# A change to a kernel

A Trainium2 kernel in Tile for eight cores. Each change is traced through the code before it is run; then its result is given, and at the end why.

## The inputs

From the reference program:

~~~python
D_MODEL = 1024
BATCH = 1
SEQ = 1024
DEPTH = 1
CTX_LEN = 256
GRID_W = 64
N_HEADS = 16
N_KV_HEADS = 4
HEAD_DIM = 64
Q_GROUP = N_HEADS // N_KV_HEADS
WINDOW = 128
BLOCK = 128
N_FOURIER_GROUPS = 4
FOURIER_GROUP_DIM = 128
FOURIER_WIDTH = N_FOURIER_GROUPS * FOURIER_GROUP_DIM
D_FF = 2816
ROPE_BASE = 10000.0
AXIS_ROT_DIM = HEAD_DIM // 2
N_MOD = 9
RMS_EPS = 1e-6
NEG_INF = -1e30
ATTN_Q_W = N_HEADS * HEAD_DIM
ATTN_KV_W = N_KV_HEADS * HEAD_DIM
Q_OFF = 0
K_OFF = Q_OFF + ATTN_Q_W
V_OFF = K_OFF + ATTN_KV_W
U_OFF = V_OFF + ATTN_KV_W
GA_OFF = U_OFF + FOURIER_WIDTH
GF_OFF = GA_OFF + D_MODEL
D_IN = GF_OFF + D_MODEL
kernel_name = "hybrid_dit_window_gqa_fnet_macaron"
_drawn_inputs = setup_float32
def setup_float32(seed: int = 0) -> dict:
    key = jax.random.key(0)
    ks = jax.random.split(key, 24)
    f32 = jnp.float32
    def dense(k, shape, fan_in, gain=1.0):
        return jax.random.normal(k, shape, f32) * (gain * fan_in ** -0.5)
    def gain_vec(k, shape):
        return 1.0 + 0.05 * jax.random.normal(k, shape, f32)
    return {
        "x": jax.random.normal(ks[0], (BATCH, SEQ, D_MODEL), f32),
        "c": jax.random.normal(ks[1], (BATCH, D_MODEL), f32),
        "ctx": jax.random.normal(ks[2], (BATCH, CTX_LEN, D_MODEL), f32),
        "c_ctx": jax.random.normal(ks[3], (D_MODEL,), f32),
        "w_ada": dense(ks[4], (DEPTH, D_MODEL, N_MOD * D_MODEL), D_MODEL, 0.5),
        "b_ada": 0.02 * jax.random.normal(ks[5], (DEPTH, N_MOD * D_MODEL), f32),
        "g_ffn1": gain_vec(ks[6], (DEPTH, D_MODEL)),
        "w_ffn1_in": dense(ks[7], (DEPTH, D_MODEL, 2 * D_FF), D_MODEL),
        "w_ffn1_out": dense(ks[8], (DEPTH, D_FF, D_MODEL), D_FF),
        "g_mix": gain_vec(ks[9], (DEPTH, D_MODEL)),
        "w_in": dense(ks[10], (DEPTH, D_MODEL, D_IN), D_MODEL),
        "attn_sink": 0.5 * jax.random.normal(ks[11], (DEPTH, N_HEADS), f32),
        "w_attn_branch": dense(ks[12], (DEPTH, ATTN_Q_W, D_MODEL), ATTN_Q_W),
        "w_fourier_branch": dense(ks[13], (DEPTH, FOURIER_WIDTH, D_MODEL), FOURIER_WIDTH),
        "w_out": dense(ks[14], (DEPTH, D_MODEL, D_MODEL), D_MODEL),
        "g_ffn2": gain_vec(ks[15], (DEPTH, D_MODEL)),
        "w_ffn2_in": dense(ks[16], (DEPTH, D_MODEL, 2 * D_FF), D_MODEL),
        "w_ffn2_out": dense(ks[17], (DEPTH, D_FF, D_MODEL), D_FF),
        "g_final": gain_vec(ks[18], (D_MODEL,)),
    }
def setup_float32(seed=0):
    import zlib
    import numpy as np
    out = dict(_drawn_inputs(seed))
    spreads = {}
    factors = {'ctx': 4.984,
     'b_ada': 3.753,
     'g_ffn1': 7.214,
     'g_mix': 8.0,
     'attn_sink': 8.0,
     'g_ffn2': 7.734}
    for name, (base, spread) in spreads.items():
        noise = np.random.default_rng([zlib.crc32(name.encode()), seed]).standard_normal(out[name].shape)
        drawn = base * np.exp(spread * noise) if base else spread * noise
        out[name] = __import__('jax').numpy.asarray(drawn.astype(out[name].dtype))
    for name, factor in factors.items():
        out[name] = (out[name] * factor).astype(out[name].dtype)
    return out
def setup_inputs():
    return {k: jnp.asarray(v).astype(jnp.bfloat16) for k, v in setup_float32(0).items()}
~~~

## The kernel

This version passes the check below. Parts that the changes do not touch are left out, as marked.

~~~python
import numpy as np
import ml_dtypes
import concourse.bass as bass
import concourse.tile as tile
from concourse import mybir
from concourse.libnrt import PhysicalAddress, get_dma_mask_from_physical, logical_to_physical_core_id
F32 = mybir.dt.float32
BF = mybir.dt.bfloat16
ACT = mybir.ActivationFunctionType
ALU = mybir.AluOpType
AX = mybir.AxisListType
EIGHT = ("core_a", "core_b", "hbm")
FOUR = ("core_a", "core_b")
NK = 8
FF = 1408
NFT = 11
SEQ = 1024
LAT = 256
CTX = 64
TOK = LAT + CTX
EPS = 1e-6
def _phys(arm, logical):
    return PhysicalAddress.from_phys(logical_to_physical_core_id(logical, arm.node_id_4 & 1, trn_type="TRN2"))
def _mask(arm, logical):
    return get_dma_mask_from_physical(arm.pa.phys, _phys(arm, logical).phys)
def _mask_of(arm, src, dst):
    return bin(get_dma_mask_from_physical(_phys(arm, src).phys, _phys(arm, dst).phys)).count("1")
# ... lines 28 to 58 left out
    scale = 1.0 / np.sqrt(128.0 * SEQ)
# ... lines 60 to 83 left out
def kernel(tc: tile.TileContext, ins: dict, outs: list) -> None:
    nc = tc.nc
    out = outs[0]
    PS = nc.SBUF_PARTITION_STRIDE_BYTES
    C = {k: nc.inline_tensor(v, name="cst_" + k) for k, v in _constants().items()}
    pid = nc.sync.partition_id()
    hpid = pid % 2
    vpid = nc.vector.partition_id()
    vh = vpid % 2
    vj = vpid // 2
    gpid = nc.gpsimd.partition_id()
    w1in, w2in, win = ins["w_ffn1_in"][0], ins["w_ffn2_in"][0], ins["w_in"][0]
    def kp(ap):
        return ap.rearrange("(k p) f -> p k f", p=128)
    with (
        tc.sbuf_pool(name="cst", bufs=1) as cp,
        tc.sbuf_pool(name="wts", bufs=1) as wp,
        tc.sbuf_pool(name="act", bufs=1) as ap_,
        tc.sbuf_pool(name="wrk", bufs=2) as wk,
        tc.psum_pool(name="psb", bufs=2) as pb,
        tc.psum_pool(name="pss", bufs=3) as pq,
        tc.psum_pool(name="pso", bufs=1) as pp_,
        tc.manual_schedule(engines={mybir.EngineType.PE}),
    ):
        n_uid = [0]
        def T(pool, shape, dt, name, **kw):
            n_uid[0] += 1
            return pool.tile(shape, dt, name=f"{name}_{n_uid[0]}", tag=kw.pop("tag", name), **kw)
        def sm():
            return T(pq, [128, 512], F32, "sm")
        def smb():
            return T(pq, [128, 512], BF, "smb", tag="sm")
        def big():
            return T(pb, [128, 2, 512], F32, "big")
        SEG = [(0, 128), (128, TOK)]
        r_m1 = T(cp, [128, 8 * 32], F32, "r_m1")
        r_m2 = T(cp, [128, 8 * 112], F32, "r_m2")
        r_y1 = [[T(ap_, [128, 4 * (b - a)], BF, f"r_y1_{a}_{c}") for c in range(2)] for a, b in SEG]
        r_kv = T(ap_, [128, 2560], BF, "r_kv")
        r_u = T(ap_, [128, 2048], BF, "r_u")
# ... lines 124 to 127 left out
        r_o = T(ap_, [128, 8 * 1024], BF, "r_o")
        shared = [r_m1, r_m2, *r_y1[0], *r_y1[1], r_kv, r_u, r_f, *r_a, *r_y2[0], *r_y2[1], r_y3, r_o]
        ident = T(cp, [128, 128], BF, "ident")
        nc.scalar.dma_start(ident[:], C["ident"][:])
# ... lines 132 to 144 left out
        GRP = [2, 3, 3, 3]
        def guard(dst, src):
            nc.vector.tensor_copy(dst[0:1], src[0:1])
        def load_in(w, name, tiles, g0, g1):
            for i in range(g0, g1):
                nf, f0 = GRP[i], sum(GRP[:i])
                t = T(wp, [128, NK, 2, nf * 128], BF, f"{name}{i}", tag=f"wfi{i}")
                if i == 1 and name == "w1i":
                    for sd in range(2):
                        guard(t[:, 0, sd, 0:1], mod[:, 0, 0:1])
                for sd in range(2):
                    nc.sync.dma_start(
                        t[:, :, sd, :], kp(w)[:, :, bass.ds(hpid * FF + (sd * 2 * FF + f0 * 128), nf * 128)]
                    )
                tiles.append(t)
        def load_out(w, name):
            v = w.rearrange("(f p) d -> p f d", p=128)
            ta = T(wp, [128, 6, 1024], BF, name + "a", tag="wfoa")
            nc.sync.dma_start(ta[:], v[:, 0:6, :])
            tb = T(wp, [128, 5, 1024], BF, name + "b", tag="wfob")
            nc.sync.dma_start(tb[:], v[:, 6:11, :])
            return [ta[:, f, :] if f < 6 else tb[:, f - 6, :] for f in range(NFT)]
        w1t = []
# ... lines 168 to 176 left out
        with tc.collective(replica_groups=[list(range(8))], shared_outs=[t[:] for t in shared], sems=20) as cc:
            sem_i = [0]
            def nsem():
                sem_i[0] += 1
                return cc.sems[sem_i[0] - 1]
            POOL = [mybir.EngineType.Pool]
            def send_all(dst, src):
                s = nsem()
                inc = cc.remote_dma_broadcast_einops(
                    dst[:].rearrange("p (r e) -> p r e", r=8), src[:], remote_sem=s, repeat="R p e -> S p R e"
                )
                cc.wait_inc(s, inc, acquire=[dst[:]])
            def send_pair(moves):
                sems = [nsem() for _ in moves]
                for arm in tc.SwitchCoreId(POOL, n=128):
                    pa = arm.pa
                    peer = PhysicalAddress.from_phys(pa.phys ^ 1)
                    for (dst, src), s in zip(moves, sems):
                        cc.remote_dma(dst, src, remote_sem=s, pid=peer.pnc, routing_id=peer.rid, dma_engine_mask=0xFFFF)
                for (dst, src), s in zip(moves, sems):
                    cc.wait_inc(s, 16, acquire=[dst])
# ... lines 198 to 225 left out
            mod = T(cp, [128, 72, 2], F32, "mod")
            def ada_mm(mps, t0, a, b):
                for t in range(a, b):
                    w = wada[t // 18]
                    nc.tensor.matmul(mps[:, 4 * (t - t0) : 4 * (t - t0) + 4], w[:, (t % 18) * 128 : (t % 18) * 128 + 128], silc[:], start=True, stop=True)
            def ada_send(mps, t0, t1, recv, nm):
                n = 2 * (t1 - t0)
                ms = T(cp, [128, n], F32, nm)
                nc.vector.tensor_reduce(
                    out=ms[:].rearrange("p (t s) -> p t s", s=2), in_=mps[:, 0 : 2 * n].rearrange("p (t l s) -> p t s l", l=2, s=2), axis=AX.X, op=ALU.add
                )
                send_all(recv, ms)
            def ada_recv(t0, t1, recv):
                nc.vector.tensor_reduce(
                    out=mod[:, t0:t1, :].rearrange("p t s -> p (t s)"), in_=recv[:].rearrange("p (r e) -> p e r", r=8), axis=AX.X, op=ALU.add
                )
                nc.vector.tensor_tensor(
                    out=mod[:, t0:t1, :], in0=mod[:, t0:t1, :], in1=vec[:, t0:t1].unsqueeze(2).broadcast_to([128, t1 - t0, 2]), op=ALU.add
                )
            def gscale(idx, g, nm):
                gs = T(cp, [128, 8, 2], F32, nm)
                nc.vector.scalar_tensor_tensor(
                    out=gs[:], in0=mod[:, 8 * idx : 8 * idx + 8, :], scalar=1.0,
                    in1=vec[:, 72 + 8 * g : 80 + 8 * g].unsqueeze(2).broadcast_to([128, 8, 2]), op0=ALU.add, op1=ALU.mult,
                )
                return gs
            def gate(idx, nm):
                t = T(cp, [128, 8, 2], F32, nm)
                nc.vector.tensor_scalar(t[:], mod[:, 8 * idx : 8 * idx + 8, :], 0.5, None, ALU.mult)
                return t
            hT = T(ap_, [128, NK, TOK], BF, "hT")
            xT = T(ap_, [128, NK, TOK], F32, "xT")
            def rstd(o_, ms):
                nc.scalar.activation(o_, ms, ACT.Ln, bias=epsc[:])
                nc.scalar.activation(o_, o_, ACT.Exp, scale=-0.5)
            def squares(st, xs, d, n):
                m = xs.shape[1]
                sq = T(wk, [128, 1280], BF, "sq")
                sv = sq[:, 0 : m * n].rearrange("p (e n) -> p e n", e=m)
                nc.scalar.activation(sv, xs, ACT.Square)
                for e in range(m):
                    nc.tensor.matmul(st[:, 0:n], mean[:], sv[:, e, :], start=d + e == 0, stop=d + e == NK - 1)
            def apply_norm(st, x, gs, sh, hout, a, b):
                n = b - a
                rs = T(wk, [128, TOK], F32, "rsb", bufs=1)
                rstd(rs[:, 0:n], st[:, 0:n])
                la, lb = min(a, LAT), min(b, LAT)
                for k in range(NK):
                    t = T(wk, [128, TOK], F32, "tn", bufs=4)
                    nc.vector.tensor_tensor(out=t[:, 0:n], in0=x[:, k, a:b], in1=rs[:, 0:n], op=ALU.mult)
                    nc.scalar.activation(hout[:, k, la:lb], t[:, 0 : lb - a], ACT.Identity, bias=sh[:, k, 0:1], scale=gs[:, k, 0:1])
                    if b > LAT:
                        nc.vector.tensor_scalar(hout[:, k, LAT:b], t[:, LAT - a : n], gs[:, k, 1:2], sh[:, k, 1:2], ALU.mult, ALU.add)
            st = T(pp_, [128, 512], F32, "po")
            mps = None
            for k in range(NK):
                tr = smb()
                for b in range(3):
                    n = 128 if b < 2 else 64
                    nc.tensor.transpose(tr[:, b * 128 : b * 128 + n], xt[:n, b, k * 128 : k * 128 + 128], ident[:n, :n])
                nc.vector.tensor_copy(xT[:, k, :], tr[:, 0:TOK])
                if k == 1:
                    mps = T(pb, [128, 2, 512], F32, "big")
                    ada_mm(mps[:, 0, :], 0, 0, 16)
                    ada_send(mps[:, 0, :], 0, 16, r_m1, "ms1")
                if k % 2 and k > 1:
                    squares(st, xT[:, k - 3 : k - 1, :], k - 3, TOK)
            squares(st, xT[:, 6:8, :], 6, TOK)
            vps = smb()
            nc.tensor.transpose(vps[:, 0:96], rows[0:96, :], ident[0:96, 0:96])
            nc.vector.tensor_copy(vec[:], vps[:, 0:96])
            ada_recv(0, 16, r_m1)
            gs1 = gscale(1, 0, "gs1")
            apply_norm(st, xT, gs1, mod[:, 0:8, :], hT, 0, TOK)
            load_in(w1in, "w1i", w1t, 1, 4)
            nc.sync.dma_start(wada[1][:], wada_r[:, 2304:4608])
            w1o = load_out(ins["w_ffn1_out"][0], "w1o")
            nc.sync.dma_start(wada[2][:], wada_r[:, 4608:6912])
            nc.sync.dma_start(wada[3][:], wada_r[:, 6912:9216])
            wm = [T(wp, [128, NK, n], BF, f"wm{i}", tag=f"wfi{i}") for i, n in enumerate((512, 768, 768))]
            pieces = [(0, 0, 1536, 256, 256), (0, 256, 1024, 128, 128), (0, 384, 1280, 128, 128)]
            pieces += [(1, 128 * t + 64 * g, 256 * g + 64 * t, 64, 512) for g in range(2) for t in range(4)]
            pieces += [(1, 512, 2048, 256, 512), (2, 0, 2304, 256, 512), (2, 256, 3072, 512, 512)]
            for i, dst, src, n, hs in pieces:
                nc.sync.dma_start(wm[i][:, :, dst : dst + n], kp(win)[:, :, bass.ds(hpid * hs + src, n)])
            def wcol(k, col, n=128):
                i = 0 if col < 512 else 1 if col < 1280 else 2
                o = col - (0, 512, 1280)[i]
                return wm[i][:, k, o : o + n]
            rot = T(cp, [128, 128], BF, "rot")
            nc.sync.dma_start(rot[:], C["rot"][:])
            cs = T(cp, [128, 2, LAT], F32, "cs")
            nc.sync.dma_start(cs[:], C["cs"][bass.ds(pid * 128, 128), :].rearrange("p (c n) -> p c n", c=2))
            dftd = T(cp, [128, 256], BF, "dftd")
            nc.sync.dma_start(dftd[:], C["dftd"][:])
            madd = T(cp, [128, 2, 640], BF, "madd")
            nc.sync.dma_start(madd[:], C["madd"][bass.ds(pid * 128, 128), :].rearrange("p (b n) -> p b n", b=2))
            sink = T(cp, [128, 8], BF, "sink")
            nc.sync.dma_start(sink[:], ins["attn_sink"][0:1, :].broadcast_to([128, 8]))
            waf = T(wp, [128, 12, 512], BF, "waf", tag="wfi3")
            wat = waf[:, 0:8, :]
            wft = waf[:, 8:12, :]
            wa_r = ins["w_attn_branch"][0]
            for o in range(2):
                for g in range(2):
                    base = (hpid * 512 if o == 0 else (1 - hpid) * 512) + g * 256
                    nc.sync.dma_start(
                        wat[64 * g : 64 * g + 64, 4 * o : 4 * o + 4, :],
                        wa_r[bass.ds(base, 256), :].rearrange("(t d) c -> d t c", d=64),
                    )
            wf_r = ins["w_fourier_branch"][0]
            for o in range(2):
                base = hpid * 256 if o == 0 else (1 - hpid) * 256
                nc.sync.dma_start(wft[:, 2 * o : 2 * o + 2, :], wf_r[bass.ds(base, 256), :].rearrange("(t p) c -> p t c", p=128))
            gfin = T(cp, [128, 1024], BF, "gfin")
            nc.sync.dma_start(gfin[:], ins["g_final"][:].rearrange("(o d) -> o d", o=1).broadcast_to([128, 1024]))
            def gemm1(wt, h, a, b, put, between):
                n = b - a
                def mm(ps, gi, i, sd, k):
                    nc.tensor.matmul(ps[:, sd, 0:n], wt[gi][:, k, sd, i * 128 : i * 128 + 128], h[:, k, a:b], start=k == 0, stop=k == NK - 1)
                def post(ps, f):
                    sl = T(wk, [128, TOK], F32, "sl", tag="tn", bufs=4)
                    nc.scalar.activation(sl[:, 0:n], ps[:, 0, 0:n], ACT.Silu)
                    nc.vector.tensor_tensor(out=put(f), in0=sl[:, 0:n], in1=ps[:, 1, 0:n], op=ALU.mult)
                two = [big(), big()]
                for k in range(NK):
                    for i in range(2):
                        for sd in range(2):
                            mm(two[i], 0, i, sd, k)
                for i in range(2):
                    post(two[i], i)
                f = 2
                for gi in range(1, 4):
                    for i in range(GRP[gi]):
                        between(f)
                        ps = big()
                        for sd in range(2):
                            for k in range(NK):
                                mm(ps, gi, i, sd, k)
                        post(ps, f)
                        f += 1
            a1 = T(ap_, [128, NFT, TOK], BF, "a1", tag="G2")
            mp2 = sm()
            def rest_of_ada(f):
                if f == 3:
                    ada_mm(mp2, 16, 16, 36)
                if f == 6:
                    ada_mm(mp2, 16, 36, 54)
                if f == 8:
                    ada_mm(mp2, 16, 54, 72)
                    ada_send(mp2, 16, 72, r_m2, "ms2")
            gemm1(w1t, hT, 0, TOK, lambda f: a1[:, f, :], rest_of_ada)
            nc.scalar.activation(tiny[:], epsc[:], ACT.Exp)
            ada_recv(16, 72, r_m2)
            gt1 = gate(2, "gt1")
            gs2 = gscale(4, 1, "gs2")
            gt2 = gate(5, "gt2")
            gs3 = gscale(7, 2, "gs3")
            gt3 = gate(8, "gt3")
            hM = T(ap_, [128, NK, TOK], BF, "hT")
            for si, (a, b) in enumerate(SEG):
                n = b - a
                s1 = [T(ap_, [128, 4, n], BF, f"s1_{si}_{c}") for c in range(2)]
                for c in range(2):
                    for e in range(4):
                        d = 4 * c + e
                        ps = sm()
                        for f in range(NFT):
                            nc.tensor.matmul(ps[:, 0:n], w1o[f][:, d * 128 : d * 128 + 128], a1[:, f, a:b], start=f == 0, stop=f == NFT - 1)
                        for lo, hi, i in [(a, min(b, LAT), 0)] + ([(LAT, b, 1)] if b > LAT else []):
                            nc.scalar.activation(s1[c][:, e, lo - a : hi - a], ps[:, lo - a : hi - a], ACT.Copy, scale=gt1[:, d, i : i + 1])
                            nc.vector.scalar_tensor_tensor(
                                out=xT[:, d, lo:hi], in0=ps[:, lo - a : hi - a], scalar=gt1[:, d, i : i + 1], in1=xT[:, d, lo:hi], op0=ALU.mult, op1=ALU.add
                            )
                send_pair([(r_y1[si][c][:], s1[c][:].rearrange("p e n -> p (e n)")) for c in range(2)])
            def norm_mix(si):
                a, b = SEG[si]
                st = T(pp_, [128, 512], F32, "po")
                for c in range(2):
                    xs = xT[:, 4 * c : 4 * c + 4, a:b]
                    nc.vector.tensor_tensor(out=xs, in0=xs, in1=r_y1[si][c][:].rearrange("p (e n) -> p e n", e=4), op=ALU.add)
                    squares(st, xs, 4 * c, b - a)
                apply_norm(st, xT, gs2, mod[:, 24:32, :], hM, a, b)
            norm_mix(0)
            def proj(ps, col, a, b):
                for k in range(NK):
                    nc.tensor.matmul(ps, wcol(k, col), hM[:, k, a:b], start=k == 0, stop=k == NK - 1)
            def rope(ps, m, blk, outs):
                cb = [cs[:, i, 128 * blk : 128 * blk + 128].unsqueeze(1).broadcast_to([128, m, 128]) for i in range(2)]
                v = lambda ap: ap.rearrange("p (t n) -> p t n", n=128)
                raw = T(wk, [128, 512], BF, "raw", bufs=1)
                nc.scalar.copy(raw[:, 0 : 128 * m], ps)
                pr = sm()
                nc.tensor.matmul(pr[:, 0 : 128 * m], rot[:], raw[:, 0 : 128 * m], start=True, stop=True)
                t1 = T(wk, [128, 512], F32, "rt1", bufs=1)
                nc.vector.tensor_tensor(out=v(t1[:, 0 : 128 * m]), in0=v(ps), in1=cb[0], op=ALU.mult)
                t2 = T(wk, [128, 512], F32, "rt2", bufs=1)
                nc.vector.tensor_tensor(out=v(t2[:, 0 : 128 * m]), in0=v(pr[:, 0 : 128 * m]), in1=cb[1], op=ALU.mult)
                nc.vector.tensor_tensor(out=outs, in0=v(t1[:, 0 : 128 * m]), in1=v(t2[:, 0 : 128 * m]), op=ALU.add)
            s_kv = T(ap_, [128, 640], BF, "s_kv", tag="s1_1_0")
            s_u = T(ap_, [128, 2, LAT], BF, "s_u", tag="s1_1_1")
            kloc = T(ap_, [128, 512], BF, "kloc")
            vl = T(ap_, [128, 4, 2, 64], BF, "vl")
            vc = T(ap_, [128, 2, 2, 64], BF, "vc")
            qT = T(ap_, [128, 2, 4, 128], BF, "qT")
            def kv(blk):
                a = 128 * blk
                pv = sm()
                for k in range(NK):
                    nc.tensor.matmul(pv[:, 0:128], hM[:, k, a : a + 128], wcol(k, 384), start=k == 0, stop=k == NK - 1)
                nc.scalar.copy(s_kv[:, 2 * a + 128 : 2 * a + 256], pv[:, 0:128])
                nc.vector.tensor_copy(vl[:, 1 + blk, :, :].rearrange("p g d -> p (g d)"), pv[:, 0:128])
                pk = sm()
                proj(pk[:, 0 : 128 + CTX * blk], 256, a, a + 128 + CTX * blk)
                if blk:
                    nc.vector.tensor_copy(s_kv[:, 512:576], pk[:, 128:192])
                return pk
            def krope(pk, blk):
                a = 128 * blk
                rope(pk[:, 0:128], 1, blk, kloc[:, 128 + a : 256 + a].unsqueeze(1))
                nc.vector.tensor_copy(s_kv[:, 2 * a : 2 * a + 128], kloc[:, 128 + a : 256 + a])
            def uu(blk):
                a = 128 * blk
                pu = sm()
                for i in range(2):
                    proj(pu[:, 128 * i : 128 * i + 128], 128 * i, a, a + 128)
                nc.scalar.copy(s_u[:, :, a : a + 128], pu[:, 0:256].rearrange("p (e n) -> p e n", e=2))
            def qq(blk):
                pq_ = sm()
                for t in range(4):
                    proj(pq_[:, 128 * t : 128 * t + 128], 512 + 128 * t, 128 * blk, 128 * blk + 128)
                return pq_
            gts = [T(ap_, [128, 4, LAT], BF, f"gates{w}") for w in range(2)]
            def gate_unit(w, m):
                ps = sm()
                proj(ps[:, 0:LAT], 1024 + 512 * w + 128 * m, 0, LAT)
                nc.scalar.activation(gts[w][:, m, :], ps[:, 0:LAT], ACT.Tanh, scale=0.5)
            pk = kv(0)
            uu(0)
            krope(pk, 0)
            pqa = qq(0)
            norm_mix(1)
            rope(pqa[:], 4, 0, qT[:, 0, :, :])
            pk = kv(1)
            pc = sm()
            proj(pc[:, 0:CTX], 384, LAT, TOK)
            nc.scalar.copy(s_kv[:, 576:640], pc[:, 0:CTX])
            krope(pk, 1)
            send_column(r_kv[:], s_kv[:], 640)
            uu(1)
            send_column(r_u[:], s_u[:].rearrange("p e n -> p (e n)"), 512)
            dn = T(wp, [128, 8, 2, LAT], BF, "dn", tag="wfoa")
            guard(dn[:, 0, 0, 0:1], s_kv[:, 0:1])
            nc.sync.dma_start(dn[:], C["dn"][bass.ds(pid * 128, 128), :].rearrange("p (t c n) -> p t c n", t=8, c=2))
            wot = T(wp, [128, 4, 1024], BF, "wot", tag="wfob")
            nc.sync.dma_start(wot[:], ins["w_out"][0].rearrange("(t p) c -> p t c", p=128))
            w2t = []
            load_in(w2in, "w2i", w2t, 0, 4)
            w2o = load_out(ins["w_ffn2_out"][0], "w2o")
            pqb = qq(1)
            gate_unit(0, 0)
            rope(pqb[:], 4, 1, qT[:, 1, :, :])
            for m in range(1, 4):
                gate_unit(0, m)
            kvs = r_kv[:].rearrange("p (j s) -> p j s", j=4)
            kctx = T(ap_, [128, 4, 64], BF, "kctx")
            vctx = T(ap_, [128, 4, 64], BF, "vctx")
            kcf = kctx[:].rearrange("p j n -> p (j n)")
            vcf = vctx[:].rearrange("p j n -> p (j n)")
            offl = 256 + ((vj + 3) % 4) * 640
            offr = ((vj + 1) % 4) * 640
            nc.vector.tensor_copy(kloc[:, 0:128], r_kv[:, bass.ds(offl, 128)])
            nc.vector.tensor_copy(kctx[:], kvs[:, :, 512:576])
            nc.vector.tensor_copy(kloc[:, 384:512], r_kv[:, bass.ds(offr, 128)])
            nc.vector.tensor_copy(vctx[:], kvs[:, :, 576:640])
            nc.vector.tensor_copy(vl[:, 0, :, :].rearrange("p g d -> p (g d)"), r_kv[:, bass.ds(offl + 128, 128)])
            nc.vector.tensor_copy(vl[:, 3, :, :].rearrange("p g d -> p (g d)"), r_kv[:, bass.ds(offr + 128, 128)])
            def vc_unit():
                for i in range(2):
                    tp = smb()
                    nc.tensor.transpose(tp[:, 0:128], vcf[:, 128 * i : 128 * i + 128], ident[:])
                    nc.vector.tensor_copy(vc[:, i, :, :].rearrange("p g d -> p (g d)"), tp[:, 0:128])
            nsk = T(cp, [128, 8], F32, "nsk")
            nc.vector.tensor_scalar(nsk[:], sink[:], -1.0, None, ALU.mult)
            mn = T(ap_, [128, 16], F32, "mn")
            zs = T(ap_, [128, 16], F32, "zs")
# ... lines 512 to 516 left out
            def score(i):
                b, g, t = heads[i]
                lo, hi = 64 * g, 64 * g + 64
                ps = big()
                lw = qT[lo:hi, b, t, :]
                nc.tensor.matmul(ps[:, 0, 0:320], lw, kloc[lo:hi, 128 * b : 128 * b + 320], start=True, stop=True)
                nc.tensor.matmul(ps[:, 1, 0:64], lw, kloc[lo:hi, 128 * b + 320 : 128 * b + 384], start=True, stop=True)
                nc.tensor.matmul(ps[:, 1, 64:320], lw, kcf[lo:hi, :], start=True, stop=True)
                jk = T(wk, [128, 2, 320], F32, "jk", tag="sq")
                nc.vector.tensor_tensor_reduce(
                    out=jk[:], in0=ps[:, :, 0:320], in1=madd[:, b, :].rearrange("p (s n) -> p s n", s=2), scale=-0.125,
                    scalar=nsk[:, 4 * g + t : 4 * g + t + 1], op0=ALU.add, op1=ALU.min, accum_out=mn[:, col[i] : col[i] + 1],
                )
                pm[i] = T(wk, [128, 640], BF, "pm", bufs=3)
                nc.scalar.activation(
                    pm[i][:], jk[:].rearrange("p s n -> p (s n)"), ACT.Exp, bias=mn[:, col[i] : col[i] + 1], scale=-1.0, accum_out=zs[:, col[i] : col[i] + 1]
                )
            def flip(i):
                tp = T(pq, [128, 640], BF, "smt", tag="sm")
                for kb in range(5):
                    nc.tensor.transpose(tp[:, 128 * kb : 128 * kb + 128], pm[i][:, 128 * kb : 128 * kb + 128], ident[:])
                pT[i] = T(wk, [128, 640], BF, "pT", bufs=3)
                (nc.scalar.copy if i % 2 else nc.vector.tensor_copy)(pT[i][:], tp[:])
            def value(i):
                b, g, t = heads[i]
                if i % 8 == 0:
                    po[b] = T(pp_, [128, 512], F32, "po")
                for kb in range(5):
                    vv = vl[:, b + kb, g, :] if kb < 3 else vc[:, kb - 3, g, :]
                    o_ = 128 * t + 64 * g
                    nc.tensor.matmul(po[b][:, o_ : o_ + 64], pT[i][:, 128 * kb : 128 * kb + 128], vv, start=kb == 0, stop=kb == 4)
            osb = {}
            def finish(b):
                c8 = slice(8 * b, 8 * b + 8)
                sv = sink[:].rearrange("p (g t) -> p t g", g=2)
                nc.vector.tensor_tensor(out=es[:, c8].rearrange("p (t g) -> p t g", g=2), in0=mn[:, c8].rearrange("p (t g) -> p t g", g=2), in1=sv, op=ALU.add)
                nc.scalar.activation(es[:, c8], es[:, c8], ACT.Exp)
                nc.vector.tensor_tensor(out=zs[:, c8], in0=zs[:, c8], in1=es[:, c8], op=ALU.add)
                nc.vector.reciprocal(zs[:, c8], zs[:, c8])
                osb[b] = T(wk, [128, 512], BF, "osb", tag="raw", bufs=1)
                nc.vector.tensor_tensor(
                    out=osb[b][:].rearrange("p (c d) -> p c d", d=64), in0=po[b][:].rearrange("p (c d) -> p c d", d=64),
                    in1=zs[:, c8].unsqueeze(2).broadcast_to([128, 8, 64]), op=ALU.mult,
                )
            def turn(b):
                tp = smb()
                for t in range(4):
                    nc.tensor.transpose(tp[:, 128 * t : 128 * t + 128], osb[b][:, 128 * t : 128 * t + 128], ident[:])
                nc.scalar.copy(aT[b][:].rearrange("p t n -> p (t n)"), tp[:])
                send_pair([(r_a[b][:], aT[b][:].rearrange("p t n -> p (t n)"))])
# ... lines 567 to 569 left out
            def four_a(t):
                ps = sm()
                for e in range(2):
                    nc.tensor.matmul(ps[:, 256 * e : 256 * e + 256], us[:, t // 2, e, 128 * (t % 2) : 128 * (t % 2) + 128], dftd[:], start=True, stop=True)
                (nc.scalar.copy if t % 2 else nc.vector.tensor_copy)(z[:, t, :, :].rearrange("p e n -> p (e n)"), ps[:])
            pfb = {}
            def four_b(e, t0, t1):
                if t0 == 0:
                    pfb[e] = sm()
                for t in range(t0, t1):
                    for sd in range(2):
                        nc.tensor.matmul(pfb[e][:, 0:LAT], z[:, t, e, 128 * sd : 128 * sd + 128], dn[:, t, sd, :], start=t + sd == 0, stop=t + sd == 8)
                if t1 == 8:
                    nc.scalar.copy(fT[:, e, :], pfb[e][:, 0:LAT])
                    if e == 1:
                        send_pair([(r_f[:], fT[:].rearrange("p e n -> p (e n)"))])
            yT = T(ap_, [128, 4, LAT], BF, "yT")
            rfv = r_f[:].rearrange("p (e n) -> p e n", e=2)
            rav = [r[:].rearrange("p (t n) -> p t n", t=4) for r in r_a]
            yfs, pas = {}, {}
            def merge_f(b):
                bs = slice(128 * b, 128 * b + 128)
                pf = sm()
                for m in range(4):
                    for i in range(4):
                        rhs = fT[:, i, bs] if i < 2 else rfv[:, i - 2, bs]
                        nc.tensor.matmul(pf[:, 128 * m : 128 * m + 128], wft[:, i, 128 * m : 128 * m + 128], rhs, start=i == 0, stop=i == 3)
                yfs[b] = T(wk, [128, 512], F32, "yf")
                v = lambda ap: ap.rearrange("p (m n) -> p m n", m=4)
                nc.vector.scalar_tensor_tensor(out=v(yfs[b][:]), in0=gts[1][:, :, bs], scalar=1.0, in1=v(pf[:]), op0=ALU.add, op1=ALU.mult)
            def merge_a(b, m0, m1):
                bs = slice(128 * b, 128 * b + 128)
                if m0 == 0:
                    pas[b] = sm()
                pa = pas[b]
                for m in range(m0, m1):
                    for i in range(8):
                        rhs = aT[b][:, i, :] if i < 4 else rav[b][:, i - 4, :]
                        nc.tensor.matmul(pa[:, 128 * m : 128 * m + 128], wat[:, i, 128 * m : 128 * m + 128], rhs, start=i == 0, stop=i == 7)
                if m1 == 4:
                    v = lambda ap: ap.rearrange("p (m n) -> p m n", m=4)
                    ya = T(wk, [128, 512], F32, "rt1", bufs=1)
                    nc.vector.scalar_tensor_tensor(out=v(ya[:]), in0=gts[0][:, :, bs], scalar=1.0, in1=v(pa[:]), op0=ALU.add, op1=ALU.mult)
                    nc.vector.tensor_tensor(out=yT[:, :, bs], in0=v(ya[:]), in1=v(yfs[b][:]), op=ALU.add)
            x2 = xT
            s2 = [[T(ap_, [128, 4, 128], BF, f"s2_{b}_{c}", tag=f"s1_0_{c}") for c in range(2)] for b in range(2)]
            def wo(b, c):
                bs = slice(128 * b, 128 * b + 128)
                ps = sm()
                for e in range(4):
                    d = 4 * c + e
                    for m in range(4):
                        nc.tensor.matmul(ps[:, 128 * e : 128 * e + 128], wot[:, m, 128 * d : 128 * d + 128], yT[:, m, bs], start=m == 0, stop=m == 3)
                for e in range(4):
                    d = 4 * c + e
                    pe = ps[:, 128 * e : 128 * e + 128]
                    nc.scalar.activation(s2[b][c][:, e, :], pe, ACT.Copy, scale=gt2[:, d, 0:1])
                    nc.vector.scalar_tensor_tensor(out=x2[:, d, bs], in0=pe, scalar=gt2[:, d, 0:1], in1=x2[:, d, bs], op0=ALU.mult, op1=ALU.add)
                if c == 1:
                    send_pair([(r_y2[b][i][:], s2[b][i][:].rearrange("p e n -> p (e n)")) for i in range(2)])
            h2 = T(ap_, [128, NK, LAT], BF, "h2", tag="hT")
            def norm_ffn2(b):
                a = 128 * b
                st = T(pp_, [128, 512], F32, "po")
                for c in range(2):
                    xs = x2[:, 4 * c : 4 * c + 4, a : a + 128]
                    nc.vector.tensor_tensor(out=xs, in0=xs, in1=r_y2[b][c][:].rearrange("p (e n) -> p e n", e=4), op=ALU.add)
                    squares(st, xs, 4 * c, 128)
                apply_norm(st, x2, gs3, mod[:, 48:56, :], h2, a, a + 128)
            fill = [lambda: vc_unit()]
            fill += [lambda m=m: gate_unit(1, m) for m in range(4)]
            fill += [lambda t=t: four_a(t) for t in range(8)]
            fill += [lambda e=e, t=t: four_b(e, t, t + 2) for e in range(2) for t in range(0, 8, 2)]
            fill += [lambda: merge_f(0), lambda: merge_f(1)]
            after = {10: lambda: finish(0), 11: lambda: turn(0), 18: lambda: finish(1)}
            nfill = [0]
            def do_fill(n):
                while nfill[0] < min(n, len(fill)):
                    fill[nfill[0]]()
                    nfill[0] += 1
            for i in range(19):
                if i < 16:
                    score(i)
                if 0 <= i - 1 < 16:
                    flip(i - 1)
                if 0 <= i - 3 < 16:
                    value(i - 3)
                do_fill(int((i + 1) * 1.5) + 1)
                if i in after:
                    after[i]()
                if i == 15:
                    merge_a(0, 0, 2)
                if i == 16:
                    merge_a(0, 2, 4)
            do_fill(len(fill))
            wo(0, 0)
            turn(1)
            wo(0, 1)
            norm_ffn2(0)
            merge_a(1, 0, 4)
            wo(1, 0)
            wo(1, 1)
            a2 = T(ap_, [128, NFT, LAT], BF, "a2", tag="G2")
            offs = [vh * 128, (1 - vh) * 128]
            offs = [(1 - vh) * 128, vh * 128]
            gemm1(w2t, h2, 0, 128, lambda f: a2[:, f, bass.ds(offs[0], 128)], lambda f: norm_ffn2(1) if f == 5 else None)
            gemm1(w2t, h2, 128, 256, lambda f: a2[:, f, bass.ds(offs[1], 128)], lambda f: None)
            nc.scalar.activation(tiny[:], epsc[:], ACT.Exp)
            x2b = T(ap_, [128, NK, 128], BF, "x2b", tag="yT")
            nc.vector.tensor_copy(x2b[:], x2[:, :, bass.ds(vh * 128, 128)])
            x2r = T(wp, [128, 1024], F32, "x2r", tag="wada", bufs=2)
            gbc = T(wp, [128, 1024], F32, "gbc", tag="wada", bufs=2)
            dg = T(ap_, [128, 8, 128], BF, "dg", tag="gates0")
            nc.vector.tensor_tensor(
                out=dg[:], in0=ident[:].unsqueeze(1).broadcast_to([128, 8, 128]), in1=gt3[:, :, 0:1].broadcast_to([128, 8, 128]), op=ALU.mult
            )
            for i in range(2):
                tp = smb()
                for k in range(4):
                    nc.tensor.transpose(tp[:, 128 * k : 128 * k + 128], x2b[:, 4 * i + k, :], ident[:])
                nc.scalar.copy(x2r[:, 512 * i : 512 * i + 512], tp[:])
                pg = sm()
                nc.tensor.matmul(pg[:], ones[:], dg[:, 4 * i : 4 * i + 4, :].rearrange("p k n -> p (k n)"), start=True, stop=True)
                nc.scalar.copy(gbc[:, 512 * i : 512 * i + 512], pg[:])
            s3 = T(wk, [128, 1024], BF, "s3", tag="rt2", bufs=1)
            for i in range(2):
                sl = slice(512 * i, 512 * i + 512)
                ps = sm()
                for f in range(NFT):
                    nc.tensor.matmul(ps[:], a2[:, f, 0:128], w2o[f][:, sl], start=f == 0, stop=f == NFT - 1)
# ... lines 700 to 739 left out
~~~

## The check

Each version is built for the chip and then run in the instruction-level simulator with its race detector on. The run must end, and the outputs must be finite and agree with the reference within bounds. A version can fail by a data race, a semaphore race, a deadlock, NaN or inf, wrong values, a read of memory that it has not written, or a refusal by the build. The simulator fills memory that was never written with NaN and refuses most reads of bytes that still belong to an earlier tile. Tile gives a tile its slot at its first write; tiles of one tag take their slots in the order in which the code first writes them, while other ready work may be reordered; a deadlock over slots is found when the kernel is built. The race detector takes semaphore waits and drains, with what follows from them, as order. Queue order serves between TensorE's matmuls and transposes, except in the row-tile case below; on another engine it does not order a compute instruction's write after an earlier compute instruction's read, whatever the distance. It also counts as data races, when nothing orders them, two engines on one PSUM bank and 32-partition quadrant, reads included; two matmuls from different row tiles of one tiling mode into one bank and quadrant; and two Pool instructions in which different Q7 cores both read or both write the same 16 partitions, the cores being counted from each operand's start partition. A wait on an engine's compute instruction covers its earlier compute instructions. Most reads of SBUF or PSUM bytes last written under another tensor's name are refused, padding included.

## Change 1, to the kernel above

~~~diff
--- before.py
+++ after.py
@@ -103,7 +103,7 @@
         tc.psum_pool(name="psb", bufs=2) as pb,
         tc.psum_pool(name="pss", bufs=3) as pq,
         tc.psum_pool(name="pso", bufs=1) as pp_,
-        tc.manual_schedule(engines={mybir.EngineType.PE}),
+        tc.manual_schedule(engines={mybir.EngineType.PE, mybir.EngineType.SP, mybir.EngineType.Activation, mybir.EngineType.DVE}),
     ):
         n_uid = [0]
         def T(pool, shape, dt, name, **kw):
@@ -297,11 +297,48 @@
             ada_recv(0, 16, r_m1)
             gs1 = gscale(1, 0, "gs1")
             apply_norm(st, xT, gs1, mod[:, 0:8, :], hT, 0, TOK)
-            load_in(w1in, "w1i", w1t, 1, 4)
+            load_in(w1in, "w1i", w1t, 1, 3)
             nc.sync.dma_start(wada[1][:], wada_r[:, 2304:4608])
-            w1o = load_out(ins["w_ffn1_out"][0], "w1o")
+            load_in(w1in, "w1i", w1t, 3, 4)
+            def gemm1(wt, h, a, b, put, between):
+                n = b - a
+                def mm(ps, gi, i, sd, k):
+                    nc.tensor.matmul(ps[:, sd, 0:n], wt[gi][:, k, sd, i * 128 : i * 128 + 128], h[:, k, a:b], start=k == 0, stop=k == NK - 1)
+                def post(ps, f):
+                    sl = T(wk, [128, TOK], F32, "sl", tag="tn", bufs=4)
+                    nc.scalar.activation(sl[:, 0:n], ps[:, 0, 0:n], ACT.Silu)
+                    nc.vector.tensor_tensor(out=put(f), in0=sl[:, 0:n], in1=ps[:, 1, 0:n], op=ALU.mult)
+                two = [big(), big()]
+                for k in range(NK):
+                    for i in range(2):
+                        for sd in range(2):
+                            mm(two[i], 0, i, sd, k)
+                for i in range(2):
+                    post(two[i], i)
+                f = 2
+                for gi in range(1, 4):
+                    for i in range(GRP[gi]):
+                        between(f)
+                        ps = big()
+                        for sd in range(2):
+                            for k in range(NK):
+                                mm(ps, gi, i, sd, k)
+                        post(ps, f)
+                        f += 1
+            a1 = T(ap_, [128, NFT, TOK], BF, "a1", tag="G2")
+            mp2 = sm()
+            def rest_of_ada(f):
+                if f == 5:
+                    ada_mm(mp2, 16, 16, 36)
+                if f == 7:
+                    ada_mm(mp2, 16, 36, 54)
+                if f == 8:
+                    ada_mm(mp2, 16, 54, 72)
+                    ada_send(mp2, 16, 72, r_m2, "ms2")
             nc.sync.dma_start(wada[2][:], wada_r[:, 4608:6912])
             nc.sync.dma_start(wada[3][:], wada_r[:, 6912:9216])
+            w1o = load_out(ins["w_ffn1_out"][0], "w1o")
+            gemm1(w1t, hT, 0, TOK, lambda f: a1[:, f, :], rest_of_ada)
             wm = [T(wp, [128, NK, n], BF, f"wm{i}", tag=f"wfi{i}") for i, n in enumerate((512, 768, 768))]
             pieces = [(0, 0, 1536, 256, 256), (0, 256, 1024, 128, 128), (0, 384, 1280, 128, 128)]
             pieces += [(1, 128 * t + 64 * g, 256 * g + 64 * t, 64, 512) for g in range(2) for t in range(4)]
@@ -339,42 +376,6 @@
                 nc.sync.dma_start(wft[:, 2 * o : 2 * o + 2, :], wf_r[bass.ds(base, 256), :].rearrange("(t p) c -> p t c", p=128))
             gfin = T(cp, [128, 1024], BF, "gfin")
             nc.sync.dma_start(gfin[:], ins["g_final"][:].rearrange("(o d) -> o d", o=1).broadcast_to([128, 1024]))
-            def gemm1(wt, h, a, b, put, between):
-                n = b - a
-                def mm(ps, gi, i, sd, k):
-                    nc.tensor.matmul(ps[:, sd, 0:n], wt[gi][:, k, sd, i * 128 : i * 128 + 128], h[:, k, a:b], start=k == 0, stop=k == NK - 1)
-                def post(ps, f):
-                    sl = T(wk, [128, TOK], F32, "sl", tag="tn", bufs=4)
-                    nc.scalar.activation(sl[:, 0:n], ps[:, 0, 0:n], ACT.Silu)
-                    nc.vector.tensor_tensor(out=put(f), in0=sl[:, 0:n], in1=ps[:, 1, 0:n], op=ALU.mult)
-                two = [big(), big()]
-                for k in range(NK):
-                    for i in range(2):
-                        for sd in range(2):
-                            mm(two[i], 0, i, sd, k)
-                for i in range(2):
-                    post(two[i], i)
-                f = 2
-                for gi in range(1, 4):
-                    for i in range(GRP[gi]):
-                        between(f)
-                        ps = big()
-                        for sd in range(2):
-                            for k in range(NK):
-                                mm(ps, gi, i, sd, k)
-                        post(ps, f)
-                        f += 1
-            a1 = T(ap_, [128, NFT, TOK], BF, "a1", tag="G2")
-            mp2 = sm()
-            def rest_of_ada(f):
-                if f == 3:
-                    ada_mm(mp2, 16, 16, 36)
-                if f == 6:
-                    ada_mm(mp2, 16, 36, 54)
-                if f == 8:
-                    ada_mm(mp2, 16, 54, 72)
-                    ada_send(mp2, 16, 72, r_m2, "ms2")
-            gemm1(w1t, hT, 0, TOK, lambda f: a1[:, f, :], rest_of_ada)
             nc.scalar.activation(tiny[:], epsc[:], ACT.Exp)
             ada_recv(16, 72, r_m2)
             gt1 = gate(2, "gt1")
@@ -383,6 +384,17 @@
             gs3 = gscale(7, 2, "gs3")
             gt3 = gate(8, "gt3")
             hM = T(ap_, [128, NK, TOK], BF, "hT")
+            def norm_mix(si):
+                a, b = SEG[si]
+                st = T(pp_, [128, 512], F32, "po")
+                for c in range(2):
+                    xs = xT[:, 4 * c : 4 * c + 4, a:b]
+                    nc.vector.tensor_tensor(out=xs, in0=xs, in1=r_y1[si][c][:].rearrange("p (e n) -> p e n", e=4), op=ALU.add)
+                    squares(st, xs, 4 * c, b - a)
+                    yield
+                apply_norm(st, xT, gs2, mod[:, 24:32, :], hM, a, b)
+                yield
+            norms = [norm_mix(si) for si in range(2)]
             for si, (a, b) in enumerate(SEG):
                 n = b - a
                 s1 = [T(ap_, [128, 4, n], BF, f"s1_{si}_{c}") for c in range(2)]
@@ -397,16 +409,15 @@
                             nc.vector.scalar_tensor_tensor(
                                 out=xT[:, d, lo:hi], in0=ps[:, lo - a : hi - a], scalar=gt1[:, d, i : i + 1], in1=xT[:, d, lo:hi], op0=ALU.mult, op1=ALU.add
                             )
-                send_pair([(r_y1[si][c][:], s1[c][:].rearrange("p e n -> p (e n)")) for c in range(2)])
-            def norm_mix(si):
-                a, b = SEG[si]
-                st = T(pp_, [128, 512], F32, "po")
-                for c in range(2):
-                    xs = xT[:, 4 * c : 4 * c + 4, a:b]
-                    nc.vector.tensor_tensor(out=xs, in0=xs, in1=r_y1[si][c][:].rearrange("p (e n) -> p e n", e=4), op=ALU.add)
-                    squares(st, xs, 4 * c, b - a)
-                apply_norm(st, xT, gs2, mod[:, 24:32, :], hM, a, b)
-            norm_mix(0)
+                        if si == 1 and d in (1, 3):
+                            next(norms[0])
+                    if si == 1 and c == 0:
+                        send_pair([(r_y1[1][0][:], s1[0][:].rearrange("p e n -> p (e n)"))])
+                if si == 0:
+                    send_pair([(r_y1[0][c][:], s1[c][:].rearrange("p e n -> p (e n)")) for c in range(2)])
+                else:
+                    send_pair([(r_y1[1][1][:], s1[1][:].rearrange("p e n -> p (e n)"))])
+            next(norms[0])
             def proj(ps, col, a, b):
                 for k in range(NK):
                     nc.tensor.matmul(ps, wcol(k, col), hM[:, k, a:b], start=k == 0, stop=k == NK - 1)
@@ -456,16 +467,25 @@
                     proj(pq_[:, 128 * t : 128 * t + 128], 512 + 128 * t, 128 * blk, 128 * blk + 128)
                 return pq_
             gts = [T(ap_, [128, 4, LAT], BF, f"gates{w}") for w in range(2)]
-            def gate_unit(w, m):
+            def gate_mm(w, blk):
                 ps = sm()
-                proj(ps[:, 0:LAT], 1024 + 512 * w + 128 * m, 0, LAT)
-                nc.scalar.activation(gts[w][:, m, :], ps[:, 0:LAT], ACT.Tanh, scale=0.5)
+                for m in range(4):
+                    proj(ps[:, 128 * m : 128 * m + 128], 1024 + 512 * w + 128 * m, 128 * blk, 128 * blk + 128)
+                return ps
+            def gate_act(ps, w, blk):
+                nc.scalar.activation(gts[w][:, :, 128 * blk : 128 * blk + 128], ps[:].rearrange("p (m n) -> p m n", m=4), ACT.Tanh, scale=0.5)
             pk = kv(0)
             uu(0)
             krope(pk, 0)
             pqa = qq(0)
-            norm_mix(1)
+            next(norms[1])
+            next(norms[1])
             rope(pqa[:], 4, 0, qT[:, 0, :, :])
+            next(norms[1])
+            pg0 = gate_mm(0, 0)
+            gate_act(pg0, 0, 0)
+            pg0 = gate_mm(1, 0)
+            gate_act(pg0, 1, 0)
             pk = kv(1)
             pc = sm()
             proj(pc[:, 0:CTX], 384, LAT, TOK)
@@ -483,10 +503,10 @@
             load_in(w2in, "w2i", w2t, 0, 4)
             w2o = load_out(ins["w_ffn2_out"][0], "w2o")
             pqb = qq(1)
-            gate_unit(0, 0)
             rope(pqb[:], 4, 1, qT[:, 1, :, :])
-            for m in range(1, 4):
-                gate_unit(0, m)
+            for w in range(2):
+                pg1 = gate_mm(w, 1)
+                gate_act(pg1, w, 1)
             kvs = r_kv[:].rearrange("p (j s) -> p j s", j=4)
             kctx = T(ap_, [128, 4, 64], BF, "kctx")
             vctx = T(ap_, [128, 4, 64], BF, "vctx")
@@ -597,20 +617,17 @@
                 yfs[b] = T(wk, [128, 512], F32, "yf")
                 v = lambda ap: ap.rearrange("p (m n) -> p m n", m=4)
                 nc.vector.scalar_tensor_tensor(out=v(yfs[b][:]), in0=gts[1][:, :, bs], scalar=1.0, in1=v(pf[:]), op0=ALU.add, op1=ALU.mult)
-            def merge_a(b, m0, m1):
+            def merge_a(b, o):
                 bs = slice(128 * b, 128 * b + 128)
-                if m0 == 0:
-                    pas[b] = sm()
-                pa = pas[b]
-                for m in range(m0, m1):
-                    for i in range(8):
-                        rhs = aT[b][:, i, :] if i < 4 else rav[b][:, i - 4, :]
-                        nc.tensor.matmul(pa[:, 128 * m : 128 * m + 128], wat[:, i, 128 * m : 128 * m + 128], rhs, start=i == 0, stop=i == 7)
-                if m1 == 4:
-                    v = lambda ap: ap.rearrange("p (m n) -> p m n", m=4)
-                    ya = T(wk, [128, 512], F32, "rt1", bufs=1)
-                    nc.vector.scalar_tensor_tensor(out=v(ya[:]), in0=gts[0][:, :, bs], scalar=1.0, in1=v(pa[:]), op0=ALU.add, op1=ALU.mult)
-                    nc.vector.tensor_tensor(out=yT[:, :, bs], in0=v(ya[:]), in1=v(yfs[b][:]), op=ALU.add)
+                pa = sm()
+                for m in range(4):
+                    for i in range(4):
+                        rhs = rav[b][:, i, :] if o else aT[b][:, i, :]
+                        nc.tensor.matmul(pa[:, 128 * m : 128 * m + 128], wat[:, 4 * o + i, 128 * m : 128 * m + 128], rhs, start=i == 0, stop=i == 3)
+                v = lambda ap: ap.rearrange("p (m n) -> p m n", m=4)
+                ya = T(wk, [128, 512], F32, "rt1", bufs=1)
+                nc.vector.scalar_tensor_tensor(out=v(ya[:]), in0=gts[0][:, :, bs], scalar=1.0, in1=v(pa[:]), op0=ALU.add, op1=ALU.mult)
+                nc.vector.tensor_tensor(out=yT[:, :, bs] if o else v(yfs[b][:]), in0=v(ya[:]), in1=v(yfs[b][:]), op=ALU.add)
             x2 = xT
             s2 = [[T(ap_, [128, 4, 128], BF, f"s2_{b}_{c}", tag=f"s1_0_{c}") for c in range(2)] for b in range(2)]
             def wo(b, c):
@@ -630,49 +647,56 @@
             h2 = T(ap_, [128, NK, LAT], BF, "h2", tag="hT")
             def norm_ffn2(b):
                 a = 128 * b
-                st = T(pp_, [128, 512], F32, "po")
+                st = sm()
                 for c in range(2):
                     xs = x2[:, 4 * c : 4 * c + 4, a : a + 128]
                     nc.vector.tensor_tensor(out=xs, in0=xs, in1=r_y2[b][c][:].rearrange("p (e n) -> p e n", e=4), op=ALU.add)
                     squares(st, xs, 4 * c, 128)
+                    yield
                 apply_norm(st, x2, gs3, mod[:, 48:56, :], h2, a, a + 128)
+                yield
             fill = [lambda: vc_unit()]
-            fill += [lambda m=m: gate_unit(1, m) for m in range(4)]
             fill += [lambda t=t: four_a(t) for t in range(8)]
             fill += [lambda e=e, t=t: four_b(e, t, t + 2) for e in range(2) for t in range(0, 8, 2)]
-            fill += [lambda: merge_f(0), lambda: merge_f(1)]
-            after = {10: lambda: finish(0), 11: lambda: turn(0), 18: lambda: finish(1)}
+            after = {12: lambda: finish(0), 13: lambda: turn(0)}
             nfill = [0]
             def do_fill(n):
                 while nfill[0] < min(n, len(fill)):
                     fill[nfill[0]]()
                     nfill[0] += 1
+            norms2 = [norm_ffn2(b) for b in range(2)]
             for i in range(19):
                 if i < 16:
                     score(i)
-                if 0 <= i - 1 < 16:
-                    flip(i - 1)
+                if 0 <= i - 2 < 16:
+                    flip(i - 2)
                 if 0 <= i - 3 < 16:
                     value(i - 3)
-                do_fill(int((i + 1) * 1.5) + 1)
-                if i in after:
-                    after[i]()
+                do_fill(int((i + 1) * 1.6))
+                if i == 11:
+                    finish(0)
+                if i == 12:
+                    turn(0)
+                if i == 14:
+                    merge_f(0)
                 if i == 15:
-                    merge_a(0, 0, 2)
-                if i == 16:
-                    merge_a(0, 2, 4)
-            do_fill(len(fill))
+                    merge_f(1)
+            finish(1)
+            merge_a(0, 0)
+            merge_a(0, 1)
             wo(0, 0)
             turn(1)
             wo(0, 1)
-            norm_ffn2(0)
-            merge_a(1, 0, 4)
+            merge_a(1, 0)
+            next(norms2[0])
+            next(norms2[0])
+            merge_a(1, 1)
+            next(norms2[0])
             wo(1, 0)
             wo(1, 1)
             a2 = T(ap_, [128, NFT, LAT], BF, "a2", tag="G2")
-            offs = [vh * 128, (1 - vh) * 128]
             offs = [(1 - vh) * 128, vh * 128]
-            gemm1(w2t, h2, 0, 128, lambda f: a2[:, f, bass.ds(offs[0], 128)], lambda f: norm_ffn2(1) if f == 5 else None)
+            gemm1(w2t, h2, 0, 128, lambda f: a2[:, f, bass.ds(offs[0], 128)], lambda f: next(norms2[1]) if f in (6, 7, 9) else None)
             gemm1(w2t, h2, 128, 256, lambda f: a2[:, f, bass.ds(offs[1], 128)], lambda f: None)
             nc.scalar.activation(tiny[:], epsc[:], ACT.Exp)
             x2b = T(ap_, [128, NK, 128], BF, "x2b", tag="yT")
~~~

### Trace

1. Hunks in order.
 - `manual_schedule` adds SP, Activation and DVE to PE: those queues now keep code order.
 - Weight loads: `load_in` split 1..3 and 3..4; `wada[2]`, `wada[3]` before `w1o`; `gemm1` and its first call move ahead of the `wm` loads; ada chunks at f 5, 7, 8 (tags wada, wfi0..3, sm, big).
 - `norm_mix` becomes a generator, two steps inside the si=1 loop; si=1 send split in two (tag po, semaphores).
 - Gates by block: `gate_mm`, `gate_act` (sm, `gts`).
 - `merge_a(b, o)` halves, sum kept in `yfs[b]`.
 - `norm_ffn2` a generator with `st = sm()`.
 - Loop: `flip(i - 2)`, fill rate 1.6, `finish(0)` at 11, `turn(0)` at 12, merges moved.
 - Tail: `norms2` steps at f 6, 7, 9; a dead `offs` line removed.

2. SP in code order and the wada ring. `x2r` carries `tag="wada", bufs=2`, which suggests two slots; the allocation of `wada` itself is left out. `wada[2]` would take the slot of `wada[0]`, whose tiles 16 and 17 are read by `ada_mm(mp2, 16, 16, 36)` at f==5. SP therefore stands at `wada[2]` until PE reaches f=5. Does PE need anything behind that DMA? Groups are f 0-1, 2-4, 5-7, 8-10; w1i1, w1i2, `wada[1]` and w1i3 all stand before `wada[2]`. So PE gets to f=5, frees both slots, `wada[2]` arrives for f=7 (tiles 36..53) and `wada[3]` for f=8 (54..71). `w1o` is first read after gemm1. No cycle.

3. Rest of SP. `wm` takes wfi0..2 after gemm1's groups 0..2, `waf` takes wfi3 after group 3; gemm1 reads nothing queued behind them. Later w2i3 also has tag wfi3 and waits for `waf`, last read in `merge_a(1, 1)`. SP is stuck there through attention, with only `w2o` printed behind it. `dn`, `wot`, `gfin`, `madd`, `sink` are ahead. The `w2o` slots (wfoa, wfob) hold `dn` and `wot`, both finished by `wo(1, 1)`; `w2o` is read after both gemm1 calls. The engine of `cc.wait_inc` is not printed; the transfers are put on `POOL`, which is not in the manual set. No printed line closes a loop.

4. norm_mix generators. `norms[0]` advances at d=1, d=3 and once after the loop: add/squares c=0, c=1, then `apply_norm`. Its input `r_y1[0]` is sent after si=0, which precedes. It touches `xT` columns 0..127, while si=1 writes 128..319. `st` is the po bank; the loop's `ps` is an sm bank, so a `first_mm` there cannot clear its bits (the Trainium skill gives the zero region as one 2 KiB bank by written quadrants). `norms[1]` takes po after `apply_norm` of `norms[0]`: two steps, `rope(pqa)`, third step, before `kv(1)` reads `hM` 128..319. All three steps are consumed.

5. Semaphores. The si=1 send formerly took two from `nsem()` in one call; now one in each of two calls. The total is unchanged against `sems=20`, each is used once, and all cores run the same order. `s_kv` (tag s1_1_0) waits for the send of `s1[0]`, which needs no later ACT work.

6. sm slots, three. Around kv: pk, pu, then pk, pr; `pqa` plus `pr`; in `kv(1)` pk, pc, pr with pc copied before `krope`. Gates: one at a time. Each gate bank holds four sequential complete groups, and a later start clears bits, not data. Output `gts[w][:, :, 128*blk:]` is [128,4,128], as is the rearranged `ps`; columns 1024..2047 map to wm1 and wm2 as before.

7. Attention loop by hand. i=0: score 0, fill 1 (`vc_unit`). i=2: flip 0. i=3: flip 1, value 0, which reads `pT[0]` and `vc`. i=10: value 7, `int(11*1.6)` = 17, the whole list of 1+8+8. i=17: flip 15; i=18: value 15. `pm` bufs=3: score(i) needs `pm[i-3]`, flipped at i-1. `pT` holds two. sm: `pfb[e]`, a flip tile, one four_a tile at most.

8. po at i=11. `value(8)` first writes `po[1]`, and `pso` has one slot; `finish(0)`, which reads `po[0]`, now stands after `value(8)` in code. Is that a deadlock? PE stops at value(8). DVE before `finish(0)` holds the reduce of score(11), whose matmuls precede value(8). ACT holds score(11)'s Exp and flip(9)'s copy (9 is odd), also fed by earlier PE work. `do_fill` adds nothing at i=11 since 17 was reached at i=10. `finish(0)` needs `mn`, `zs`, `po[0]`, all written by value(7) or earlier. So DVE reaches the reading `tensor_tensor`, po is freed, and PE goes on. It is a stall, not a cycle. `osb[0]` has tag raw, last used by rope.

9. Receives. `turn(0)` at 12 sends `r_a[0]`; `r_f` is sent at i=10; `merge_f` at 14 and 15 reads it, so `yfs` exists for both b (bufs 2) before `merge_a`. `gts[1]` for both blocks is already complete.

10. merge_a arithmetic: o=0 writes yfs + (g+1)·own, o=1 writes yT = that + (g+1)·peer. `wat[:, 4*o+i]` matches the old i<4 and i>=4 split. The in-place add has identical patterns for `out` and `in1`, with `ya` and `yfs` both from partition 0, so the quadrant warning for two SBUF inputs does not apply.

11. Tail. `norms2[0]`: `st` in sm lives across `merge_a(1, 1)`: two live. `r_y2[0]` is sent in `wo(0, 1)`, before. `wo(1, 0)` refills `s2` slots after the earlier send, with no later ACT dependence. `norms2[1]`: f=6, 7, 9 exhaust three steps, so `h2` 128..255 is written before the second gemm1; its `r_y2[1]` comes from `wo(1, 1)`. gemm1 itself uses only big.

12. DVE and ACT order elsewhere: `guard` on w1i1 follows `ada_recv(0, 16)`; `guard` on dn waits for `w1o`, already read; the r_kv copies follow `send_column`, whose body is left out. Lines 700 to 739 are left out, so their slot order cannot be walked. No SBUF tile grows.

13. Weighing: no value, race or bounds fault is found, and every slot wait resolves. The riskiest new access is value(8) into po before `finish(0)` in code, closed by `do_fill` being exhausted and DVE's earlier work coming from PE before value(8). Next is SP held at w2i3, with only `w2o` printed behind it. The forecast is a pass, with remaining doubt on in-order queues across the omitted lines.

Verdict before the run: it passes the check (chance of passing: 77 in 100).

### Result

The version passed the check.

## Why change 1 passed

A near version deadlocked:

~~~text
concourse.bass_interp.DeadlockException: Deadlock detected!
Tile w2i3_188_2261 (needed by I-2262, InstDMACopy from kernel.py::156) is waiting for a slot of tag 'wfi3' of pool 'wts' (bufs=1); all of that tag's slots are held by waf_101_628.
Tile po_321_3627 (needed by I-3631, InstMatmult from kernel.py::267) is waiting for a slot of tag 'po' of pool 'pso' (bufs=1); all of that tag's slots are held by po_320_3610.
If the tiles on a line above must be live at the same time, raise bufs= for their tag or give some of them another tag.
Core 0, ins I-2263, InstDMACopy from kernel.py::156 deadlocked waiting for instruction I-2262, InstDMACopy from kernel.py::156 to start in instruction I-2263
[cut]
~~~

From that version to this one:

~~~diff
--- before.py
+++ after.py
@@ -620,16 +620,13 @@
             def merge_a(b, o):
                 bs = slice(128 * b, 128 * b + 128)
-                if o == 0:
-                    pas[b] = T(pp_, [128, 512], F32, "po")
-                pa = pas[b]
+                pa = sm()
                 for m in range(4):
                     for i in range(4):
                         rhs = rav[b][:, i, :] if o else aT[b][:, i, :]
-                        nc.tensor.matmul(pa[:, 128 * m : 128 * m + 128], wat[:, 4 * o + i, 128 * m : 128 * m + 128], rhs, start=i + o == 0, stop=i + o == 4)
-                if o:
-                    v = lambda ap: ap.rearrange("p (m n) -> p m n", m=4)
-                    ya = T(wk, [128, 512], F32, "rt1", bufs=1)
-                    nc.vector.scalar_tensor_tensor(out=v(ya[:]), in0=gts[0][:, :, bs], scalar=1.0, in1=v(pa[:]), op0=ALU.add, op1=ALU.mult)
-                    nc.vector.tensor_tensor(out=yT[:, :, bs], in0=v(ya[:]), in1=v(yfs[b][:]), op=ALU.add)
+                        nc.tensor.matmul(pa[:, 128 * m : 128 * m + 128], wat[:, 4 * o + i, 128 * m : 128 * m + 128], rhs, start=i == 0, stop=i == 3)
+                v = lambda ap: ap.rearrange("p (m n) -> p m n", m=4)
+                ya = T(wk, [128, 512], F32, "rt1", bufs=1)
+                nc.vector.scalar_tensor_tensor(out=v(ya[:]), in0=gts[0][:, :, bs], scalar=1.0, in1=v(pa[:]), op0=ALU.add, op1=ALU.mult)
+                nc.vector.tensor_tensor(out=yT[:, :, bs] if o else v(yfs[b][:]), in0=v(ya[:]), in1=v(yfs[b][:]), op=ALU.add)
             x2 = xT
             s2 = [[T(ap_, [128, 4, 128], BF, f"s2_{b}_{c}", tag=f"s1_0_{c}") for c in range(2)] for b in range(2)]
@@ -651,5 +648,5 @@
             def norm_ffn2(b):
                 a = 128 * b
-                st = T(pp_, [128, 512], F32, "po")
+                st = sm()
                 for c in range(2):
                     xs = x2[:, 4 * c : 4 * c + 4, a : a + 128]
~~~

The weakest place is the tail, where `merge_a(1, 0)`, two `next(norms2[0])` steps and `merge_a(1, 1)` follow each other on an in-order PE queue. The pool `pso` has `bufs=1`. The near version took `po` for `pas[b]` at `o == 0` and freed it only after the `o == 1` half. In between, `norm_ffn2` asked for `po` for `st`.

The message says that po_321_3627, needed by matmul I-3631, waits for the slot held by po_320_3610. Its line 267, counted back from the hunk at 297, is the matmul of `squares`, so po_321 is `st`. The tile numbered just before it, with exactly room for the sixteen matmuls of `merge_a(1, 0)` between ids 3610 and 3627, is `pas[1]`. The `squares` matmul then blocks the second half that would free the slot. The last read of `waf` is in that blocked half, so w2i3 waits for `wfi3` too.

This version closes it with `pa = sm()` in each half, read at once by DVE, and `st = sm()`: two of three sm slots live. The deciding rule is in the code (one slot, PE order) and in the message.

The near version also had a fault that its deadlock hid, not run. By the PSUM page, each later `m` start clears the bank's bits, so the second half would overwrite the first for m = 0 to 2. `start=i == 0, stop=i == 3`, with the sum kept in `yfs`, avoids that.

On a chip. No chip run of this version is shown, and a pass in the simulator leaves that open.

The trace in hindsight. The forecast was right. Step 11 decided the place that the near version broke: `st` in sm lives across `merge_a(1, 1)`, "two live", against three slots. Step 10 supplied the other half, the sum carried in `yfs` instead of in an open PSUM tile. Step 13 ranked `value(8)` before `finish(0)` as riskiest; that walk is sound, though the near run broke in the tail. 

Step 2's wada ring rested on an inference from `bufs=2`, and steps 3 and 12 left open `send_column`, lines 700 to 739 and the engine of `cc.wait_inc`. The wait holds no engine by default, and the pass settles the rest for the simulator only.

To carry over. When a change splits an accumulation or a norm into steps interleaved on an in-order engine, list which single-slot PSUM tile stays open between the steps and whether an intervening step first writes the same tag. Check also whether another start in that bank clears bits that the later half relies on.
